# A change to a kernel

A Trainium2 kernel in raw Bass. Each change is traced through the code before it is run; then its result is given, and at the end why.

## The inputs

From the reference program:

~~~python
D_MODEL = 1024
BATCH = 1
SEQ = 256
DEPTH = 2
CTX_LEN = 256
GRID_W = 64
EPS = 1e-6
BR_WIDTH = D_MODEL // 2
N_BRANCH = 3
DA_SUB = 64
DA_VDIM = 2 * DA_SUB
DA_HEADS = BR_WIDTH // DA_VDIM
DA_QK = DA_HEADS * 2 * DA_SUB
BLOCK_Q = 128
ROPE_BASE = 10000.0
ROPE_NF = DA_SUB // 4
HY_WIDTH = BR_WIDTH
HY_SHORT = 3
HY_BANDS = 16
HY_EMB = 1 + 2 * HY_BANDS
HY_HIDDEN = 64
HY_TARGET = 1e-2
HY_FAST_DECAY = 0.3
HY_SLOW_DECAY = 1.5
HY_MIN_DECAY = math.log(HY_TARGET) / HY_SLOW_DECAY
HY_MAX_DECAY = math.log(HY_TARGET) / HY_FAST_DECAY
GM_WIDTH = BR_WIDTH
GM_GROUPS = 8
GM_CHUNK = 128
COL_K = 0
COL_V = COL_K + DA_QK
COL_Q = COL_V + BR_WIDTH
COL_GA = COL_Q + DA_QK
COL_HY = COL_GA + BR_WIDTH
COL_GB = COL_HY + 3 * HY_WIDTH
COL_GM = COL_GB + BR_WIDTH
COL_GC = COL_GM + 2 * GM_WIDTH
COL_MG = COL_GC + BR_WIDTH
COL_END = COL_MG + N_BRANCH * D_MODEL
DEPTH_2 = 1
HEAD_DIM = 64
ROPE_DIM = HEAD_DIM // 4
ROPE_THETA = 500000.0
NORM_EPS = 1e-6
ATTN_SCALE = HEAD_DIM ** -0.5
def setup_inputs(seed=0):
    out = dict(first_inputs(seed))
    for name, value in second_inputs(seed + 1).items():
        if name != "x":
            out[name + "_2"] = value
    return out
def setup_inputs(seed=0):
    import zlib
    import numpy as np
    out = dict(_drawn_inputs(seed))
    spreads = {}
    factors = {'ada_b': 2.77,
     'da_lambda': 6.628,
     'da_subln': 5.5,
     'hy_short_b': 3.892,
     'gm_ln_g': 8.0,
     'gm_ln_b': 8.0,
     'gm_bs': 3.044,
     'nsa_q_gain_2': 6.534,
     'nsa_kc_gain_2': 8.0,
     'nsa_ks_gain_2': 8.0,
     'nsa_kw_gain_2': 8.0,
     'nsa_pe_k_2': 8.0,
     'nsa_pe_v_2': 3.997,
     'moba_q_gain_2': 6.482,
     'moba_k_gain_2': 7.4,
     'g_ple_2': 3.849}
    for name, (base, spread) in spreads.items():
        noise = np.random.default_rng([zlib.crc32(name.encode()), seed]).standard_normal(out[name].shape)
        drawn = base * np.exp(spread * noise) if base else spread * noise
        out[name] = __import__('jax').numpy.asarray(drawn.astype(out[name].dtype))
    for name, factor in factors.items():
        out[name] = (out[name] * factor).astype(out[name].dtype)
    return out
~~~

## The kernel

This version passes the check below. Parts that the changes do not touch are left out, as marked.

~~~python
import math
import numpy as np
import concourse.bass as bass
from concourse import mybir
F32 = mybir.dt.float32
F32R = mybir.dt.float32r
I32 = mybir.dt.int32
ACT = mybir.ActivationFunctionType
ALU = mybir.AluOpType
AXX = mybir.AxisListType.X
P = 128
D = 1024
KT = D // P
TOK = 256
ALL = 2 * TOK
BR = 512
BT = BR // P
HEADS = 4
DEPTH = 2
EPS = 1e-6
RAW = 4
SPLIT = 4
AHEAD = 2
AHEAD_HI = 3
PARTS = (0, 2, 6, 8)
FILL = [1] * 7 + [2], [1] * 8
LN_FILL = [[3, 3, 3, 3], [3, 3]]
EARLY_SEL = 10
KEPT_SEL = 6
CROSS_SUMS = (18, 20, 22, 24, 25, 27, 29, 31)
CROSS_SQ = ((0, 1, 2, 3, 4), (5,), (6, 7), ())
# ... lines 32 to 38 stand in the diff
ROPE = ((0, 3), (3, 6), (6, 8))
D_FF = 2816
FT = D_FF // P
NCMP = 15
NEG = -1e30
TWO_PI = 2.0 * math.pi
MAGIC = 1.5 * 2.0 ** 23
CONST_0 = [("cond", P, KT * 32)]
CONST_A = [("ident", P, P), ("mean_all", P, P), ("eps", P, 1), ("zero", P, 1), ("ones", P, 1), ("mean_col", P, 15 + P),
           ("ada_b0", P, 24), ("ada_b1", P, 24), ("norm_pre0", P, 8), ("norm_pre1", P, 8), ("norm_post0", P, 8), ("norm_post1", P, 8),
           ("subln0", P, 1), ("subln1", P, 1), ("lambda", P, 512)]
CONST_B = [("hy_z", 33, TOK)] + [(f"hy_{n}{l}", r, c) for l in range(DEPTH) for n, r, c in
           (("w1", 33, 64), ("b1", 64, 1), ("w2", 64, 64), ("b2", 64, 1), ("freq", 64, 2), ("sw", P, 48), ("bias", P, 4))] + \
          [("rope", P, ALL), ("perm1", P, P), ("inv_freq", P, 1), ("head_gain", P, 15), ("causal", P, P), ("cmp_add", P, 2 * NCMP),
           ("cmp_any", P, 2), ("cmp_own", 8 * NCMP, 8), ("perm2", P, P), ("head_win", P, 26 + P), ("block_mean", P, P), ("pe_k", P, 16), ("pe_v", P, 16),
           ("g_mix", P, 8), ("g_ffn", P, 8), ("g_ple", P, 8)]
FILTER_COLS = TOK + 64 + 1 + 64 + 1 + 2
QUAD = [(0, 0), (0, 1), (1, 0), (1, 1), (0, 2), (1, 2), (2, 0), (2, 1), (2, 2), (0, 3), (1, 3), (2, 3), (3, 0), (3, 1), (3, 2), (3, 3)] + \
       [(i, k) for k in range(4, KT) for i in (0, 1)] + [(i, k) for i in (2, 3) for k in range(4, KT)]
def pi_parts():
    parts, rest = [], TWO_PI
    for _ in range(3):
        scale = 2.0 ** (8 - math.ceil(math.log2(rest)))
        part = math.floor(rest * scale) / scale
        parts.append(part)
        rest -= part
    return parts + [float(np.float32(rest))]
class Tally:
# ... lines 67 to 184 left out
class Kernel:
# ... lines 186 to 189 left out
    def __init__(self, nc, ins, out):
# ... lines 191 to 197 left out
        M, G = self.M, self.G
# ... lines 199 to 203 left out
    def mark(self, sem, *key):
        self.count[sem] = self.count.get(sem, 0) + 1
        if self.dry:
            assert key not in self.table, key
            self.table[key] = (sem, self.count[sem])
            return None, 1
        assert self.table[key] == (sem, self.count[sem]), key
        return self.sems[sem], 1
    def at(self, *key):
        if self.dry:
            return None, 0
        sem, value = self.table[key]
        return self.sems[sem], value
# ... lines 217 to 222 left out
    def landed(self, name):
        if self.dry:
            return None, 0
        return self.sems["in_" + name], self.table[name]
# ... lines 227 to 233 left out
    def raw_landed(self, t):
        if t < FRONT:
            return self.landed(f"ada{t}")
# ... lines 237 to 246 left out
    def memory(self):
        nc, sb = self.nc, self.sb
        self.G = [nc.alloc_psum_tensor(f"gemm_bank{i}", [P, 512], F32) for i in range(4)]
        self.M = [nc.alloc_psum_tensor(f"misc_bank{i}", [P, 512], F32) for i in range(4)]
# ... lines 251 to 254 left out
        at = nc.sbuf_base
# ... lines 256 to 258 left out
        at = nc.sbuf_base
        self.arena = sb("arena", [P, 24, ALL])
        self.arena_r = nc.alloc_sbuf_tensor_at("arena_r", [P, 24, ALL], F32R, offset=at)
        at = nc.sbuf_base
        self.y = sb("y", [P, 12, ALL])
        self.y_r = nc.alloc_sbuf_tensor_at("y_r", [P, 12, ALL], F32R, offset=at)
        self.tmp = sb("tmp", [P, 5, ALL])
        self.shared = sb("shared", [P, 2048])
        self.stat = sb("stat", [P, 40])
        self.sq_sum = sb("sq_sum", [P, ALL])
# ... lines 269 to 283 left out
        self.const_a = sb("const_a", [P, sum(c for _, _, c in CONST_A)])
        self.const_b = sb("const_b", [P, sum(c for _, _, c in CONST_B)])
        self.c = {}
        for whole, parts in ((self.const_0, CONST_0), (self.const_a, CONST_A), (self.const_b, CONST_B)):
# ... lines 288 to 333 left out
        self.cmp_stat = self.sq_sum[:, 0:32].rearrange("p (s h) -> p s h", s=2)
        self.pair_stat = [self.stat[:, 18 * e:18 * e + 18] for e in range(2)]
# ... lines 336 to 354 left out
    def pe_feature_joined(self, T, bank, hi, lo, begun=None):
        s = 1 if T.kind in ("ffg", "ffu") else 0
        for k in range(KT):
# ... lines 358 to 360 left out
            self.pe.matmul(bank[:, :], hi[:, c], self.hi_lo(k, s), start=(k == 0), stop=False)
            m = self.pe.matmul(bank[:, 0:TOK], lo[:, c], self.hi(k, s), start=False, stop=(k == KT - 1))
# ... lines 363 to 388 left out
    def pe_feature(self, T, bank, hi, lo, begun=None, col=0):
        if T.kind == "wout":
            h_hi, h_lo = ([half[:, k, 0:T.n] for k in range(KT)] for half in (self.mh, self.ml))
        elif T.l:
            h_hi, h_lo = ([half(k, 0) for k in range(KT)] for half in (self.hi, self.lo))
        else:
            h_hi, h_lo = ([half[:, k, 0:T.n] for k in range(KT)] for half in (self.hhi, self.hlo))
        for i in range(KT):
# ... lines 397 to 401 left out
            m = self.three(bank[:, 0:T.n], hi[:, c], lo[:, c], h_hi[k], h_lo[k], i == 0, i == KT - 1)
        return m
    def pe_tiles(self, n):
        for _ in range(n):
            self.pe_tile(self.tiles[self.pe_next])
            self.pe_next += 1
    def pe_tile(self, T):
# ... lines 409 to 416 left out
        if kind == "ada":
# ... lines 418 to 420 left out
            raw, bank = self.raw_tile(T.t), self.ada_bank(T)
# ... lines 422 to 426 left out
            for kk in range(2):
                c = 32 * ((2 * q + kk) % 4)
                m = pe.matmul(bank[c:c + 32, :], self.cond_w[:, 2 * q + kk, :], raw[:, kk * BR:(kk + 1) * BR], start=(q < 2), stop=(q >= 2), tile_position=(0, c))
# ... lines 430 to 508 left out
        if (l, g) in ASIDE:
            b = self.M[3]
            if (l, g) == ASIDE[1]:
                pe.wait_ge(*self.at("turned", *ASIDE[0]))
        else:
            b = self.pe_bank(self.extra["ada", l, g])
        pe.wait_ge(*self.at("rows", l, g))
        for i in range(4):
            m = pe.transpose(b[:, i * P:(i + 1) * P], rows[:, i * P:(i + 1) * P], self.ident)
        m.then_inc(*self.mark("pe_turn", "ada_turn", l, g))
    def ada_bank(self, T):
        return self.M[2] if (T.l, T.j[0]) in ASIDE else self.G[T.use % 4]
    def pe_ff_gate(self, T):
        if T.use >= 4:
            self.pe.wait_ge(*self.at("evac", T.use - 4))
        if T.j == 2:
            self.pe.wait_ge(*self.at("rstd", "g_ffn"))
        return self.M[T.use % 4]
    def pe_sum(self, stage, k, n, first=None, last=None):
        if stage in POOLED:
            if k == KT - 1:
                self.pe_pooled(stage, n)
            return
        first, last = k == 0 if first is None else first, k == KT - 1 if last is None else last
        self.pe.wait_ge(*self.at("sq", stage, k))
        self.pe.matmul(self.sum_bank.get(stage, self.M[0])[:, 0:n], self.c["mean_all"], self.tmp[:, k % 2, 0:n], start=first, stop=last).then_inc(*self.mark("pe_sum", "summed", stage, k))
    def pe_pooled(self, stage, n):
        bank = self.sum_bank.get(stage, self.M[0])[:, 0:n]
        self.pe.wait_ge(*self.at("pooled", stage, KT - 2))
# ... lines 538 to 553 stand in the diff
        pe, c = self.pe, self.c
        hid = self.hid(l)
        if s:
            pe.wait_ge(*self.at("hid", l, 0))
        pe.matmul(self.M[1][0:64, 0:TOK], c[f"hy_w{s + 1}{l}"], hid if s else c["hy_z"], start=True, stop=True).then_inc(*self.mark("pe_filter", "hid_mm", l, s))
    def pe_taps(self, l):
        pe, hid = self.pe, self.hid(l)
        pe.wait_ge(*self.at("hid", l, 1))
        pe.wait_ge(*self.landed(f"hy_w3{l}"))
        for part in range(2):
            for t in range(2):
                if l == 0 and part and t:
                    pe.wait_ge(*self.at("root", "x0", 1))
                pe.matmul(self.tap_bank(l, 2 * part + t)[:, :], hid[:, t::2], self.hy_w3[:, part * BR:(part + 1) * BR], start=True, stop=True).then_inc(*self.mark("pe_filter", "taps_mm", l, 2 * part + t))
    def tap_bank(self, l, i):
        return self.M[i if l else (i + 1) % 4]
    def tap_rows(self, l):
        b = 16 if l else 0
        return self.arena[:, b:b + 4, :], self.arena[:, b + 4:b + 8, :], self.y[:, 0:4, :] if l else self.arena[:, 8:12, :]
    def pe_tap_norm(self, l):
        pe, sq = self.pe, self.tap_rows(l)[1][:, 0, :]
        pe.wait_ge(*self.at("tap_add", l))
        for i in range(BT):
            m = pe.matmul(self.M[l][:, i:i + 1], sq[:, i * P:(i + 1) * P], self.c["ones"], start=True, stop=True)
        m.then_inc(*self.mark("pe_filter", "tap_norm", l))
    def spec_bank(self, l, i):
        if l == 0:
            return self.M[i]
        return self.M[1 + i] if i < 3 else self.G[self.extra["spec", 1] % 4]
    def pe_spec(self, l):
        pe, sd = self.pe, self.tap_rows(l)[2]
        pe.wait_ge(*self.at("tap_root", l))
        pe.wait_ge(*self.at("tap_sd", l))
        pe.wait_ge(*self.landed("dft"))
        for part in range(2):
            for par in range(2):
                if l and part and par:
                    self.pe_bank(self.extra["spec", 1])
                pe.matmul(self.spec_bank(l, 2 * part + par)[:, :], self.dft[:, par, part * P:(part + 1) * P], sd[:, 2 * part + par, :], start=True, stop=True).then_inc(*self.mark("pe_filter", "spec_mm", l, 2 * part + par))
    def pe_front(self):
        pe = self.pe
# ... lines 595 to 604 stand in the diff
    def pe_quad(self):
        pe, n = self.pe, 0
        tiles = self.tiles[FRONT:FRONT + 4]
        for step, (i, k) in enumerate(QUAD):
            T = tiles[i]
            s, c = T.t % SPLIT, slice(k * P, (k + 1) * P)
            if k == 0:
                pe.wait_ge(*self.at("tile_lo", T.t))
                self.pe_bank(T.use)
            if k == n:
                pe.wait_ge(*self.at("h", T.l, k))
                n += 1
            m = self.three(self.G[T.use % 4][:, 0:T.n], self.whi[:, s, c], self.wlo[:, s, c], self.hhi[:, k, 0:T.n], self.hlo[:, k, 0:T.n], k == 0, k == KT - 1)
            if k == KT - 1:
                m.then_inc(*self.mark("tile_used", "used", T.t))
            if step in QUAD_ADA:
                self.pe_tiles(2)
            elif step == QUAD_HIDDEN:
                self.pe_hidden(0, 1)
            elif step in QUAD_TURN:
                self.pe_turn(*ASIDE[QUAD_TURN.index(step)])
        assert self.pe_next == FRONT
        self.pe_next += 4
    def rows(self, l, g):
        return self.front_rows if (l, g) in self.FRONT_GROUPS else self.late_rows
    def half(self, s):
        return slice(s * TOK, (s + 1) * TOK)
    def pe_cross_sum(self, s, k):
        self.pe.wait_ge(*self.at("sq", ("res", 0, s), k))
        self.pe.matmul(self.M[0][:, self.half(s)], self.c["mean_all"], self.tmp[:, k % 2, self.half(s)], start=(k == 0), stop=(k == KT - 1)).then_inc(*self.mark("pe_sum", "summed", ("res", 0, s), k))
# ... lines 635 to 659 left out
    def pe_cross_step(self, T, k, side):
        w, s = slice(k * P, (k + 1) * P), T.t % SPLIT
        return self.three(self.G[T.use % 4][:, self.half(side)], self.whi[:, s, w], self.wlo[:, s, w], self.hi(k, side), self.lo(k, side), k == 0, k == KT - 1)
# ... lines 663 to 670 left out
    def pe_first(self):
# ... lines 672 to 678 left out
        self.pe.wait_ge(*self.landed("const_b"))
# ... lines 680 to 766 left out
    def pe_conv(self, l):
# ... lines 768 to 771 left out
        pe.wait_ge(*self.landed("idft"))
# ... lines 773 to 797 left out
    def pe_gmlp(self, l):
        pe, ntt = self.pe, 2 if l else 4
        vt = self.arena[:, 20:24, :]
        for t in range(ntt):
# ... lines 802 to 805 left out
            if t == 0:
                pe.wait_ge(*self.landed(f"gm_ws{l}"))
                pe.wait_ge(*self.at("conv_y", l, 0 if l else 1, BT - 1))
            for j in range(BT):
                for g in range(2):
                    half = slice(g * 64, g * 64 + 64)
                    m = pe.matmul(self.M[t][half, j * P:(j + 1) * P], vt[:, t, j * P + g * 64:j * P + g * 64 + 64], self.gm_ws[:, 2 * j + g, :], start=True, stop=True, tile_position=(0, g * 64))
            m.then_inc(*self.mark("pe_gmlp", "mix", l, t))
    def pe_block1(self, l):
# ... lines 815 to 831 left out
        for o in range(KT):
# ... lines 833 to 837 left out
            if o:
                self.pe_sum(("out", l), o - 1, n)
# ... lines 840 to 845 left out
        self.pe_sum(("out", l), KT - 1, n)
# ... lines 847 to 852 left out
        for k in range(KT):
            self.pe_sum(("res", l), k, n)
# ... lines 855 to 922 left out
    def pe_pair_values(self, p):
        i, j = divmod(p, 4)
        pe, mm, bank, n = self.pe, self.pe.matmul, self.pair_banks[p % 2][0], i + 1
# ... lines 926 to 929 left out
        for ab, o in enumerate(halves):
            h = 2 * j + ab
            mm(bank[o, 0:P], self.vc_blocks[:, h // 4, h % 4, :], self.PTc[:, i, :], start=True, stop=False)
        for kind in range(2):
            for kt in range(n):
                for ab, o in enumerate(halves):
                    b, c = self.region(p, ab, kind)
                    mm(bank[o, 0:P], self.VS[:, kt, kind * P + ab * 64:kind * P + ab * 64 + 64], self.PT[:, b, c + kt * P:c + (kt + 1) * P], start=False, stop=(kind == 1 and kt == i))
        for kt in range(n):
            for ab, o in enumerate(halves):
                (b, c), hd = self.region(p, ab, 2), (2 * j + ab) * 64
                m = mm(bank[o, P:2 * P], self.VM[:, kt, hd:hd + 64], self.PT[:, b, c + kt * P:c + (kt + 1) * P], start=(kt == 0), stop=(kt == i))
        m.then_inc(*self.mark("pe_att2", "pv2", p))
    def pe_block2(self):
        pe, mm = self.pe, self.pe.matmul
        b = self.M[1]
        pe.wait_ge(*self.landed("head_spread"))
        pe.wait_ge(*self.landed("ck_w2"))
        pe.wait_ge(*self.landed("cv_w2"))
# ... lines 949 to 1007 left out
        for o in range(KT):
            self.pe_tiles(1)
            if o:
                self.pe_sum("g_ffn", o - 1, TOK)
        self.pe_tiles(1)
        self.pe_sum("g_ffn", KT - 1, TOK)
        self.pe_tiles(2 * FT - 1 + FT)
        self.pe_tiles(1)
        for i in range(3):
            self.pe_sum("g_ple", i, TOK)
        self.pe_tiles(1)
        for i in range(3, 7):
            self.pe_sum("g_ple", i, TOK)
# ... lines 1021 to 1023 left out
        self.pe_sum("g_ple", 7, TOK)
# ... lines 1025 to 1040 left out
    def act_sq(self, stage, k, n, src):
        if k >= 2:
            self.act.wait_ge(*(self.at("pooled", stage, max(1, k - 2)) if stage in POOLED else self.at("summed", stage, k - 2)))
        return self.act.activation(self.tmp[:, k % 2, 0:n], src, ACT.Square)
    def act_root(self, stage, n):
        self.act.wait_ge(*self.at("summed", stage, KT - 1))
        self.act.activation(self.tmp[:, 2, 0:n], self.sum_bank.get(stage, self.M[0])[:, 0:n], ACT.Sqrt, bias=self.c["eps"]).then_inc(*self.mark("act_root", "root", stage))
# ... lines 1048 to 1061 left out
    def act_tile(self, T):
# ... lines 1063 to 1099 left out
        elif kind == "hy":
            act.wait_ge(*self.at("used", T.t))
            act.activation(self.arena[:, j, 0:n], b[:, 0:n], ACT.Identity, bias=self.sw[l][:, j, 3:4], scale=self.sw[l][:, j, 1:2]).then_inc(*self.mark("act_hy", "hy_mid", l, j))
# ... lines 1103 to 1125 left out
        elif kind == "wout":
            act.wait_ge(*self.at("used", T.t))
            act.wait_ge(*self.at("mod_gate", l))
            for s in range(n // TOK):
                t = slice(s * TOK, (s + 1) * TOK)
                act.activation(self.branch_out(j, s), b[:, t], ACT.Identity, bias=self.c["zero"], scale=self.mods[l][:, 16 + j, s:s + 1])
            self.act_sq(("out", l), j, n, b[:, 0:n]).then_inc(*self.mark("act_evac", "evac", T.use))
            self.also("sq", ("out", l), j)
        elif kind == "head":
# ... lines 1135 to 1137 left out
            act.activation(self.Z[:, self.SLOTS[j], :], b[:, 0:TOK], ACT.Identity, bias=self.c["zero"], scale=self.c["head_gain"][:, j:j + 1]).then_inc(*self.mark("act_head", "head_z", j))
# ... lines 1139 to 1152 left out
        elif kind == "wout2":
            if j >= 2:
                act.wait_ge(*self.at("pooled", "g_ffn", max(1, j - 2)))
            act.wait_ge(*self.at("evac", T.use))
            act.activation(self.tmp[:, j % 2, 0:TOK], self.x[:, j, 0:TOK], ACT.Square).then_inc(*self.mark("act_sq", "sq", "g_ffn", j))
# ... lines 1158 to 1167 left out
        elif kind == "ffu":
            th = self.tmp[:, T.use % 2, TOK:ALL]
            act.wait_ge(*self.at("used", T.t))
            act.activation(self.tmp[:, 3 + T.use % 2, TOK:ALL], b[:, TOK:ALL], ACT.Copy).then_inc(*self.mark("act_ffn", "ffu_low", j))
            act.wait_ge(*self.at("ffn_mul", j))
            act.activation(self.ah[:, j, :], th, ACT.Copy, scale=0.5).then_inc(*self.mark("act_ffn", "ffn_hi", j))
        elif kind == "pgate":
            act.wait_ge(*self.at("evac", T.use))
            act.activation(self.y[:, j, 0:TOK], self.y[:, j, 0:TOK], ACT.Tanh, scale=0.5).then_inc(*self.mark("act_ple", "ple_tanh", j))
    def act_merged(self, l, k, n):
        self.act.activation(self.mh[:, k, 0:n], self.y[:, k, 0:n], ACT.Copy, scale=0.5).then_inc(*self.mark("act_half", "merged_hi", l, k))
    def kept(self, k):
        return self.arena[:, k if k < KT else k + 8, TOK:ALL]
    def act_hidden(self, l, s):
        self.act.wait_ge(*self.at("hid_arg", l, s))
        self.act.activation(self.hid(l), self.tmp[0:64, 3, TOK:ALL], ACT.Sin).then_inc(*self.mark("act_filter", "hid", l, s))
    def act_tap_sq(self, l):
        act, (taps, sq, _) = self.act, self.tap_rows(l)
        act.wait_ge(*self.at("taps", l))
        for n in range(4):
            act.activation(sq[:, n, :], taps[:, n, :], ACT.Square).then_inc(*self.mark("act_filter", "tap_sq", l, n))
    def act_tap_root(self, l):
        self.act.wait_ge(*self.at("tap_norm", l))
        self.act.activation(self.hy_rs[:], self.M[l][:, 0:BT], ACT.Sqrt, bias=self.c["zero"]).then_inc(*self.mark("act_filter", "tap_root", l))
    def act_kern(self, l, part):
        self.act.wait_ge(*self.at("spec_mm", l, 2 * part + 1))
        self.act.activation(self.odd[:, part, :], self.spec_bank(l, 2 * part + 1)[:, :], ACT.Copy).then_inc(*self.mark("act_filter", "kern_odd", l, part))
        if l and part == 1:
# ... lines 1196 to 1215 stand in the diff
    def act_first(self):
        self.act_tiles(1, split=False)
        self.act_tiles(3)
        self.act_tap_sq(0)
        self.act_tiles(2)
        self.act_tap_root(0)
        self.act_tiles(1)
        for part in range(2):
            self.act_kern(0, part)
        self.act_tiles(1)
        self.act.wait_ge(*self.landed("const_b"))
    def act_exps(self, l, u):
        nkeys, c = self.units(l)[u][0][2], 10 * (u % 2)
        self.act.wait_ge(*self.at("maxima", l, u))
        for m in range(2):
            self.act.activation(self.tmp[:, m, 0:nkeys], self.M[m][:, 0:nkeys], ACT.Exp, bias=self.stat[:, c + 2 + m:c + 3 + m], scale=0.125, accum_out=self.stat[:, c + 4 + m:c + 5 + m]).then_inc(*self.mark("act_exp", "exp", l, u, m))
    def act_attention(self, l):
        act, units = self.act, self.units(l)
        n = len(units)
        self.act_exps(l, 0)
        self.act_tiles(1)
        for u in range(n):
            (q_off, k_off, nkeys), h, i = units[u]
            nkt = nkeys // P
            if l:
                self.act_tiles(FILL[0][u])
            elif u % 2 == 0:
                self.act_hi()
# ... lines 1244 to 1261 left out
        act.activation(self.tmp[:, 2, 0:P], self.M[0][:, 0:P], ACT.Sqrt, bias=self.c["eps"]).then_inc(*self.mark("act_att", "head_root", l))
    def act_conv(self, l):
# ... lines 1264 to 1266 left out
            act.wait_ge(*self.at("u_turned", l, i))
            act.activation(self.arena[:, 12 + i, :], self.M[i][:, :], ACT.Copy).then_inc(*self.mark("act_conv", "ut", l, i))
        self.act_tiles(1)
        for c in range(BT):
            act.activation(self.y[:, 4 + c, 0:seqs * TOK], self.arena[:, 4 + c, 0:seqs * TOK], ACT.Identity, bias=self.c["zero"], scale=self.c[f"hy_bias{l}"][:, c:c + 1]).then_inc(*self.mark("act_conv", "biased", l, c))
        for s in range(seqs):
            for part in range(2):
                act.wait_ge(*self.at("fwd", l, s, part, 1))
                if s:
                    act.wait_ge(*self.at("split", l, s - 1, part))
                act.activation(self.odd[:, part, :], self.M[2 * part + 1][:, :], ACT.Copy).then_inc(*self.mark("act_conv", "odd", l, s, part))
            self.act_tiles(4 if l else 2)
            if s + 1 < seqs:
                self.act_tiles(1)
    def ln_moments(self, ntt):
        return self.stat[:, 20:20 + 2 * ntt].rearrange("p (t v) -> p t v", v=2), self.stat[:, 28:28 + ntt]
    def act_gmlp(self, l):
        act, ntt = self.act, 2 if l else 4
        moments, roots = self.ln_moments(ntt)
        if l == 0:
            self.act_hi()
        act.wait_ge(*self.at("ln_var", l, ntt - 1))
        act.activation(roots, moments[:, :, 1], ACT.Sqrt, bias=self.c["eps"]).then_inc(*self.mark("act_gmlp", "ln_root", l))
        for t in range(ntt - 1):
            self.act_tiles(LN_FILL[l][t])
        if l == 0:
            self.act_tiles(1, split=False)
        self.act_tiles(LN_FILL[l][-1] - (l == 0))
    def act_h(self):
# ... lines 1296 to 1301 stand in the diff
                    self.act.activation(self.lam_e[l][:, 0:2], self.lam_e[l][:, 0:2], ACT.Exp).then_inc(*self.mark("act_mod", "lam_exp", l))
                self.act_tiles(4, split=False)
            if k % 2:
                self.act_h_sum(k)
            self.act.wait_ge(*self.at("h_sum", 0, k))
            t = self.tmp[:, (0, 1, 3, 4)[k % 4], :]
            self.act.activation(self.hhi[:, k, :], t, ACT.Copy).then_inc(*self.mark("act_half", "h_hi", 0, k))
            if k in (1, 2):
                self.act_hi()
    def act_h_sum(self, k):
        act, t = self.act, self.tmp[:, (0, 1, 3, 4)[k % 4], :]
        act.wait_ge(*self.at("normed", k))
        act.wait_ge(*self.at("mod" if k >= KT // 2 else "mod_begun", 0))
        if k >= 4:
            act.wait_ge(*self.at("h", 0, k - 4))
        for s in range(2):
            c = slice(s * TOK, (s + 1) * TOK)
            m = act.activation(t[:, c], self.arena[:, 12 + k, c], ACT.Identity, scale=self.modA[:, k, s:s + 1], bias=self.mods[0][:, k, s:s + 1])
        m.then_inc(*self.mark("act_h", "h_sum", 0, k))
    def act_hn(self, gain):
        for k in range(KT):
            self.act.wait_ge(*self.at("hn_sum", gain, k))
            self.act.activation(self.hi(k, 0), self.tmp[:, (0, 1, 3, 4)[k % 4], 0:TOK], ACT.Copy).then_inc(*self.mark("act_half", "hn_hi", gain, k))
    def act_cross_sq(self, s, k):
        self.act.wait_ge(*self.at("x_new", 0, s, k))
        if k >= 2:
            self.act.wait_ge(*self.at("summed", ("res", 0, s), k - 2))
        self.act.activation(self.tmp[:, k % 2, self.half(s)], self.x[:, k, self.half(s)], ACT.Square).then_inc(*self.mark("act_sq", "sq", ("res", 0, s), k))
    def act_cross_root(self, stage, s):
        self.act.activation(self.tmp[:, 2, self.half(s)], self.M[0][:, self.half(s)], ACT.Sqrt, bias=self.c["eps"]).then_inc(*self.mark("act_root", "root", stage, s))
    def act_cross_h(self, s):
        for k in range(KT):
            self.act.wait_ge(*self.at("h_sum", 1, s, k))
            self.act.activation(self.hi(k, s), self.tmp[:, (0, 1, 3, 4)[k % 4], self.half(s)], ACT.Identity, bias=self.mods[1][:, k, s:s + 1]).then_inc(*self.mark("act_half", "h_hi", 1, s, k))
    def act_cross(self):
        act = self.act
        act.wait_ge(*self.at("summed", ("out", 0), KT - 1))
        for s in range(2):
            self.act_cross_root(("out", 0), s)
# ... lines 1341 to 1346 left out
        act.wait_ge(*self.at("summed", ("res", 0, 0), KT - 1))
        self.act_cross_root(("res", 0), 0)
# ... lines 1349 to 1354 left out
        act.wait_ge(*self.at("summed", ("res", 0, 1), KT - 1))
        self.act_cross_root(("res", 0), 1)
        self.act_cross_h(1)
    def act_block1(self, l):
# ... lines 1359 to 1381 left out
        for o in range(KT):
            if o == 5 - 4 * l:
                act.activation(self.stat[:, 38:39], self.c["eps"], ACT.Sqrt, bias=self.c["zero"])
            self.act_tiles(3 if l == 0 and o in WOUT_ADA else 1)
            if l == 0 and o in (1, 3):
                self.act_hidden(1, o // 2)
# ... lines 1388 to 1393 left out
        for k in range(KT):
            act.wait_ge(*self.at("x_new", l, k))
            self.act_sq(("res", l), k, n, self.x[:, k, 0:n]).then_inc(*self.mark("act_sq", "sq", ("res", l), k))
# ... lines 1397 to 1419 left out
    def act_pair_exps(self, p):
        i, j = divmod(p, 4)
        act, st = self.act, self.pair_stat[p % 2]
        for ab in range(2):
            act.wait_ge(*self.at("maxima2", p, ab))
            for kind in range(3):
                c = 3 * ab + kind
                m = act.activation(self.E[:, ab, kind, 0:P * (i + 1)], self.score(p, ab, kind), ACT.Exp, bias=st[:, c:c + 1], scale=self.factor[:, i, j, ab, kind:kind + 1], accum_out=st[:, 6 + c:7 + c])
# ... lines 1428 to 1432 left out
    def act_block2(self):
# ... lines 1434 to 1456 left out
        act.activation(self.hr, self.M[0][0:32, 0:TOK], ACT.Sqrt, bias=self.c["eps"][0:32, :])
        act.activation(kc_r, b[:, 0:NCMP], ACT.Sqrt, bias=self.c["eps"]).then_inc(*self.mark("act_head", "hr_root"))
# ... lines 1459 to 1478 left out
        act.wait_ge(*self.landed("ple"))
        act.activation(self.ph, self.ple, ACT.Copy).then_inc(*self.mark("act_half", "ple_hi"))
        self.act_tiles(FT)
        for i, o in enumerate(self.DORDER):
            act.wait_ge(*self.at("dacc", o))
            act.activation(self.hi(o, 0), self.x[:, o, 0:TOK], ACT.Copy, scale=self.c["g_ple"][:, o:o + 1]).then_inc(*self.mark("act_half", "hn_hi", "g_ple", o))
            self.act_sq("g_ple", i, TOK, self.x[:, o, 0:TOK]).then_inc(*self.mark("act_sq", "sq", "g_ple", i))
# ... lines 1486 to 1489 left out
    def scalar_program(self):
# ... lines 1491 to 1494 left out
        act.dma_start(self.const_a[:], ins["const_a"]).then_inc(*self.landing("const_a"))
        act.wait_ge(*self.landed("const_0"))
# ... lines 1497 to 1506 left out
    def dve_rstd(self, stage, n):
        self.dve.wait_ge(*self.at("root", stage))
# ... lines 1509 to 1522 left out
    def dve_tile(self, T):
# ... lines 1524 to 1540 left out
        elif kind == "sel":
            br, pair, o = j
            th, acc = self.tmp[:, T.use % 2, 0:n], self.y[:, 2 * pair + o, 0:n]
            dve.wait_ge(*self.at("sel_tanh", T.use))
            if br == 0:
                dve.scalar_tensor_tensor(acc, th, 1.0, b[:, 0:n], ALU.add, ALU.mult).then_inc(*self.mark("dve_evac", "evac", T.use))
            else:
                self.own(dve.scalar_tensor_tensor(th, th, 1.0, b[:, 0:n], ALU.add, ALU.mult))
                dve.tensor_tensor(acc, acc, th, ALU.add).then_inc(*self.mark("dve_evac", "evac", T.use))
            if br == 2 and 2 * pair + o:
                self.dve_merged(l, 2 * pair + o - 1, n)
        elif kind == "term" and l and 4 * j[0] + j[1] < KEPT_SEL:
            dve.wait_ge(*self.at("used", T.t))
            for o in range(2):
                k = 2 * j[1] + o
                acc, th, term = self.y[:, k, 0:n], self.kept(KT * j[0] + k), self.G[(T.use + o) % 4][:, 0:n]
                if j[0] == 0:
                    dve.scalar_tensor_tensor(acc, th, 1.0, term, ALU.add, ALU.mult).then_inc(*self.mark("dve_evac", "evac", T.use + o))
                else:
                    self.own(dve.scalar_tensor_tensor(th, th, 1.0, term, ALU.add, ALU.mult))
                    dve.tensor_tensor(acc, acc, th, ALU.add).then_inc(*self.mark("dve_evac", "evac", T.use + o))
# ... lines 1562 to 1580 left out
                    dve.scalar_tensor_tensor(self.lo(k, 0), self.acc2[:, k, :], 0.5, self.hi(k, 0).bitcast(F32), ALU.mult, ALU.subtract).then_inc(*self.mark("dve_half", "merged", 2, k))
# ... lines 1582 to 1613 left out
        self.dve.scalar_tensor_tensor(self.ml[:, k, 0:n], self.y[:, k, 0:n], 0.5, self.mh[:, k, 0:n].bitcast(F32), ALU.mult, ALU.subtract).then_inc(*self.mark("dve_half", "merged", l, k))
# ... lines 1615 to 1622 left out
        self.dve.scalar_tensor_tensor(self.al[:, f, :], th, 0.5, self.ah[:, f, :].bitcast(F32), ALU.mult, ALU.subtract).then_inc(*self.mark("dve_half", "ffn_lo", f))
    def dve_half(self, gain, k, s):
        self.dve.wait_ge(*self.at("hn_hi", gain, k))
        self.dve.scalar_tensor_tensor(self.lo(k, s), self.x[:, k, 0:TOK], self.c[gain][:, k:k + 1], self.hi(k, s).bitcast(F32), ALU.mult, ALU.subtract).then_inc(*self.mark("dve_half", "hn", gain, k))
    def dve_turned(self, l, g):
        aside = (l, g) in ASIDE
        bank = self.M[3] if aside else self.G[self.extra["ada", l, g] % 4]
        self.dve.wait_ge(*self.at("ada_turn", l, g))
        strips = bank[:, :].rearrange("p (m q s) -> p m s q", m=4, q=4)[:, :, 0:2, :]
# ... lines 1632 to 1649 left out
    def dve_hidden(self, l, s):
        v, c = self.dve, self.c
        arg, k = self.tmp[0:64, 3, TOK:ALL], self.tmp[0:64, 4, 0:TOK]
        v.wait_ge(*self.at("hid_mm", l, s))
        self.own(v.tensor_scalar(arg, self.M[1][0:64, 0:TOK], c[f"hy_b{s + 1}{l}"], c[f"hy_freq{l}"][:, s:s + 1], ALU.add, ALU.mult))
        self.dve_sine(arg, k).then_inc(*self.mark("dve_filter", "hid_arg", l, s))
    def dve_taps(self, l):
        v, a = self.dve, self.tap_rows(l)[0]
        v.wait_ge(*self.landed(f"hy_decay{l}"))
        for i in (2, 0, 1, 3):
            v.wait_ge(*self.at("taps_mm", l, i))
            m = v.tensor_tensor(a[:, i, :], self.tap_bank(l, i)[:, :], self.decay[:, i % 2, :], ALU.mult)
            if i == 2:
                self.own(m)
                v.memset(a[0:1, 2, :], 0.0)
        m.then_inc(*self.mark("dve_filter", "taps", l))
    def dve_tap_add(self, l):
        v, sq = self.dve, self.tap_rows(l)[1]
        v.wait_ge(*self.at("tap_sq", l, 3))
        self.own(v.tensor_tensor(sq[:, 0:2, :], sq[:, 0:2, :], sq[:, 2:4, :], ALU.add))
        v.tensor_tensor(sq[:, 0, :], sq[:, 0, :], sq[:, 1, :], ALU.add).then_inc(*self.mark("dve_filter", "tap_add", l))
    def dve_tap_rs(self, l):
        self.dve.wait_ge(*self.at("tap_root", l))
        self.dve.reciprocal(self.hy_rs[:], self.hy_rs[:]).then_inc(*self.mark("dve_filter", "hy_rs", l))
    def dve_tap_sd(self, l):
        v, (a, _, sd) = self.dve, self.tap_rows(l)
        v.wait_ge(*self.at("taps", l))
        v.tensor_tensor(sd[:, 0:2, :], a[:, 0:2, :], a[:, 2:4, :], ALU.add)
        v.tensor_tensor(sd[:, 2:4, :], a[:, 0:2, :], a[:, 2:4, :], ALU.subtract).then_inc(*self.mark("dve_filter", "tap_sd", l))
    def dve_kern(self, l):
        v = self.dve
        for part, k in enumerate((self.kre, self.kim)):
            even, odd = self.spec_bank(l, 2 * part)[:, :], self.odd[:, part, :]
            v.wait_ge(*self.at("spec_mm", l, 2 * part))
            v.wait_ge(*self.at("kern_odd", l, part))
            v.tensor_tensor(k[:, 0, :], even, odd, ALU.add)
            if part:
                m = v.scalar_tensor_tensor(k[:, 1, :], even, -1.0, odd, ALU.mult, ALU.add)
# ... lines 1688 to 1709 stand in the diff
        v.wait_ge(*self.landed("ctx"))
        self.dve_normed(0, 2)
        self.dve_tiles(FRONT, split=False)
        self.dve_turned(0, 2)
        self.dve_mod_half(0)
        self.dve_next = FRONT
    def dve_lambdas(self):
        v = self.dve
        for l in range(DEPTH):
            v.wait_ge(*self.at("lam_exp", l))
            e = self.lam_e[l]
            self.own(v.tensor_tensor(e[:, 2:3], e[:, 1:2], e[:, 0:1], ALU.subtract))
            v.tensor_scalar(e[:, 3:4], e[:, 2:3], -(0.8 - 0.6 * math.exp(-0.3 * l)), None, ALU.add).then_inc(*self.mark("dve_mod", "lam", l))
    def dve_first(self):
        self.dve_tiles(2, split=False)
        self.dve_tiles(1)
        self.dve_taps(0)
        self.dve_tiles(1)
        self.dve_tap_sd(0)
        self.dve_tiles(1)
        self.dve_tap_add(0)
        self.dve_tap_rs(0)
        self.dve.wait_ge(*self.landed("const_b"))
    def dve_trig(self, i, part):
        v, arg, k = self.dve, self.tmp[:, 3, 0:TOK], self.tmp[:, 4, 0:TOK]
        if part == 0:
            v.wait_ge(*(self.at("trig", 0) if i else self.landed("pos")))
            self.own(v.tensor_copy(k, self.pos[:]))
# ... lines 1738 to 1749 left out
    def dve_maxima(self, l, u):
        v, nkeys, c, st = self.dve, self.units(l)[u][0][2], 10 * (u % 2), self.stat
# ... lines 1752 to 1755 left out
    def dve_attention(self, l):
        v, st, units = self.dve, self.stat, self.units(l)
# ... lines 1758 to 1856 left out
    def dve_gmlp(self, l):
        v, st, ntt, early = self.dve, self.stat, 2 if l else 4, 1 if l else 2
# ... lines 1859 to 1868 left out
        for name in ("ln_g", "ln_b", "gm_bs"):
            v.wait_ge(*self.landed(f"{name}{l}"))
# ... lines 1871 to 1900 left out
    def dve_mod_half(self, part):
        v, mod = self.dve, self.mods[0]
        half = slice(4 * part, 4 * part + 4)
        shift_scale = mod[:, 0:16, :].rearrange("p (a k) s -> p a k s", a=2)[:, :, half, :]
        bias = self.c["ada_b0"][:, 0:16].rearrange("p (a k) -> p a k", a=2)[:, :, half].unsqueeze(3).broadcast_to([P, 2, 4, 2])
        for g in (part, 2 + part):
            v.wait_ge(*(self.at("turned", 0, g) if (0, g) in ASIDE else self.at("evac", self.extra["ada", 0, g])))
        self.own(v.tensor_tensor(shift_scale, shift_scale, bias, ALU.add))
        gain = self.both("norm_pre0", 8)[:, half, :]
        v.scalar_tensor_tensor(self.modA[:, half, :], mod[:, 8 + 4 * part:12 + 4 * part, :], 1.0, gain, ALU.add, ALU.mult).then_inc(*self.mark("dve_mod", "mod" if part else "mod_begun", 0))
    def dve_mod_gate(self, l):
        v, mod, b = self.dve, self.mods[l], self.both(f"ada_b{l}", 24)
        v.wait_ge(*self.at("evac", self.extra["ada", l, 5]))
        self.own(v.tensor_tensor(mod[:, 16:24, :], mod[:, 16:24, :], b[:, 16:24, :], ALU.add))
        v.tensor_tensor(mod[:, 16:24, :], mod[:, 16:24, :], self.both(f"norm_post{l}", 8), ALU.mult).then_inc(*self.mark("dve_mod", "mod_gate", l))
    def dve_h_sum(self, k):
        v, mod, A, t = self.dve, self.mods[0], self.modA, self.tmp[:, (0, 1, 3, 4)[k % 4], :]
        v.wait_ge(*self.at("mod" if k >= KT // 2 else "mod_begun", 0))
        v.wait_ge(*self.at("normed", k))
        for s in range(2):
            c = slice(s * TOK, (s + 1) * TOK)
            m = v.tensor_scalar(t[:, c], self.arena[:, 12 + k, c], A[:, k, s:s + 1], mod[:, k, s:s + 1], ALU.mult, ALU.add)
        m.then_inc(*self.mark("dve_h", "h_sum", 0, k))
    def dve_h_lo(self, k):
        v = self.dve
        v.wait_ge(*self.at("h_hi", 0, k))
        v.tensor_tensor(self.hlo[:, k, :], self.tmp[:, (0, 1, 3, 4)[k % 4], :], self.hhi[:, k, :].bitcast(F32), ALU.subtract).then_inc(*self.mark("dve_half", "h", 0, k))
    def dve_h(self):
        v = self.dve
        self.dve_h_sum(0)
        self.dve_lo()
        self.dve_h_lo(0)
        self.dve_normed(2, 3)
        self.dve_h_sum(2)
        self.dve_h_lo(1)
        self.dve_lo()
        self.dve_normed(3, 4)
        self.dve_h_lo(2)
        self.dve_lo()
# ... lines 1940 to 1950 stand in the diff
        self.dve_h_lo(4)
        v.wait_ge(*self.at("hid", 0, 1))
        self.dve_h_sum(6)
        for k in range(5, KT):
            self.dve_h_lo(k)
        self.dve_lambdas()
    def dve_hn(self, gain):
        v, slots = self.dve, (0, 1, 3, 4)
        self.dve_rstd({"g_mix": ("res", 1)}.get(gain, gain), TOK)
        for k in range(KT + 1):
            if k < KT:
                t = self.tmp[:, slots[k % 4], 0:TOK]
                v.scalar_tensor_tensor(t, self.x[:, k, 0:TOK], self.c[gain][:, k:k + 1], self.tmp[:, 2, 0:TOK], ALU.mult, ALU.mult).then_inc(*self.mark("dve_h", "hn_sum", gain, k))
            if k:
                q = k - 1
                v.wait_ge(*self.at("hn_hi", gain, q))
                v.tensor_tensor(self.lo(q, 0), self.tmp[:, slots[q % 4], 0:TOK], self.hi(q, 0).bitcast(F32), ALU.subtract).then_inc(*self.mark("dve_half", "hn", gain, q))
    def dve_cross_rstd(self, stage, s):
        r = self.tmp[:, 2, self.half(s)]
        self.dve.wait_ge(*self.at("root", stage, s))
        self.dve.reciprocal(r, r).then_inc(*self.mark("dve_rstd", "rstd", stage, s))
        self.dve.wait_ge(*self.at("rstd", stage, s))
    def dve_cross_new(self, s, k):
        v, c = self.dve, self.half(s)
        out, x = self.branch_out(k, s), self.x[:, k, c]
        self.own(v.tensor_tensor(out, out, self.tmp[:, 2, c], ALU.mult))
        v.tensor_tensor(x, x, out, ALU.add).then_inc(*self.mark("dve_x", "x_new", 0, s, k))
    def dve_cross_h(self, s):
        v, c, mod = self.dve, self.half(s), self.mods[1]
# ... lines 1980 to 1985 left out
                v.scalar_tensor_tensor(self.lo(q, s), self.tmp[:, (0, 1, 3, 4)[q % 4], c], mod[:, q, s:s + 1], self.hi(q, s).bitcast(F32), ALU.add, ALU.subtract).then_inc(*self.mark("dve_half", "h", 1, s, q))
# ... lines 1987 to 2004 left out
    def dve_block1(self, l):
# ... lines 2006 to 2034 left out
        for o in range(KT):
            self.dve_tiles(3 if l == 0 and o in WOUT_ADA else 1)
            if l == 0 and o in (0, 2):
                self.dve_hidden(1, o // 2)
# ... lines 2039 to 2054 left out
    def dve_compress(self, which):
        v, pe_t = self.dve, self.c[f"pe_{which}"]
        v.wait_ge(*self.at("cmp_pair", which))
        for g in range(2):
            for half in range(2):
                jj = slice(8 * half, 8 * half + 8)
                blocks = self.cmp_pair[:, g, 8 * half:8 * half + 8 * NCMP].rearrange("p (n b) -> p b n", b=8)
# ... lines 2062 to 2120 left out
        self.dve.scalar_tensor_tensor(self.halves[:, j:j + 5:4, ALL + TOK:2 * ALL], self.Y[:, :, j, :], 1.0, self.halves[:, j:j + 5:4, ALL:ALL + TOK].bitcast(F32), ALU.mult, ALU.subtract).then_inc(*self.mark("dve_half", "att_lo", j))
# ... lines 2122 to 2209 left out
        v.scalar_tensor_tensor(self.pl, self.ple, 1.0, self.ph.bitcast(F32), ALU.mult, ALU.subtract).then_inc(*self.mark("dve_half", "ple_lo"))
# ... lines 2211 to 2240 left out
    def pool_sums(self, stage, n):
        pool, acc = self.pool, self.sq_sum[:, 0:n]
        pool.wait_ge(*self.at("sq", stage, 0))
        for k in range(1, KT - 1):
            pool.wait_ge(*self.at("sq", stage, k))
            if k > 1:
                pool.wait_ge(*self.at("pooled", stage, k - 1))
            pool.tensor_tensor(acc, self.tmp[:, 0, 0:n] if k == 1 else acc, self.tmp[:, k % 2, 0:n], ALU.add).then_inc(*self.mark("pool_sum", "pooled", stage, k))
# ... lines 2249 to 2276 left out
    def sync_program(self):
# ... lines 2278 to 2290 left out
        for g in range(3):
            sp.wait_ge(*self.landed(f"out{g}"))
# ... lines 2293 to 2318 left out
def _layout(i):
# ... lines 2320 to 2431 left out
    def rotation(half, width, rotated):
        m = np.zeros((P, P), f)
        for x in range(P):
            if x % 64 < rotated:
                if x % width < half:
                    m[x + half, x] = -1.0
                else:
                    m[x - half, x] = 1.0
# ... lines 2440 to 2463 left out
    for n in range(14):
        for half in range(2):
            sp[2 * n + half, n, half * 64:half * 64 + 64] = 1.0
    a["head_win"], a["head_spread"] = win, sp
    a["block_mean"] = np.kron(np.eye(2, dtype=f), np.full((64, 64), 1.0 / 64, f))
    a["mean_all"], a["eps"], a["zero"], a["ones"] = np.full((P, P), 1.0 / D, f), np.full((P, 1), EPS, f), np.zeros((P, 1), f), np.ones((P, 1), f)
    a["mean_col"] = np.zeros((P, 15 + P), f)
    a["mean_col"][:, 15] = 1.0 / P
    for whole, parts in (("const_0", CONST_0), ("const_a", CONST_A), ("const_b", CONST_B)):
        packed, at = np.zeros((P, sum(c for _, _, c in parts)), f), 0
# ... lines 2474 to 2489 left out
~~~

## The check

Each version is built for the chip and then run in the instruction-level simulator with its race detector on. The run must end, and the outputs must be finite and agree with the reference within bounds. A version can fail by a data race, a semaphore race, a deadlock, NaN or inf, wrong values, a read of memory that it has not written, or a refusal by the build. The simulator fills memory that was never written with NaN and refuses most reads of bytes that still belong to an earlier tile.

## Change 1, to the kernel above

~~~diff
--- before.py
+++ after.py
@@ -32,7 +32,7 @@
 CROSS_KEYS = ((0, 0), (1, 0), (2, 0), (0, 1), (1, 1), (3, 0), (2, 1), (3, 1))
 FRONT_ADA = (0, 2, 1, 3)
 ASIDE = ((0, 1), (0, 3))
-QUAD_ADA, QUAD_TURN, QUAD_HIDDEN = (2, 5, 8, 11), (7, 13), 4
+QUAD_ADA, QUAD_TURN, QUAD_HIDDEN = (1, 3, 6, 8), (5, 10), 9
 FRONT = 4 * len(FRONT_ADA)
 LANDINGS = 8
 WOUT_ADA = {0: (4, (0, 1)), 1: (4, (2, 3)), 3: (5, (0, 1)), 4: (5, (2, 3))}
@@ -538,16 +538,14 @@
         self.pe.matmul(bank, self.c["mean_all"], self.sq_sum[:, 0:n], start=True, stop=False)
         self.pe.wait_ge(*self.at("sq", stage, KT - 1))
         self.pe.matmul(bank, self.c["mean_all"], self.tmp[:, (KT - 1) % 2, 0:n], start=False, stop=True).then_inc(*self.mark("pe_sum", "summed", stage, KT - 1))
-    def pe_first_sum(self, k):
-        self.pe.wait_ge(*self.at("sq", "x0", 0, k))
-        self.pe.matmul(self.M[0][:, self.half(0)], self.c["mean_all"], self.tmp[:, k % 2, self.half(0)], start=(k == 0), stop=(k == KT - 1)).then_inc(*self.mark("pe_sum", "summed", "x0", 0, k))
-    def pe_first_pooled(self):
-        pe, bank = self.pe, self.M[0][:, self.half(1)]
-        pe.wait_ge(*self.at("root", "x0", 0))
-        pe.wait_ge(*self.at("pooled", "x0", KT - 2))
-        pe.matmul(bank, self.c["mean_all"], self.sq_sum[:, self.half(1)], start=True, stop=False)
-        pe.wait_ge(*self.at("sq", "x0", 1, KT - 1))
-        pe.matmul(bank, self.c["mean_all"], self.tmp[:, (KT - 1) % 2, self.half(1)], start=False, stop=True).then_inc(*self.mark("pe_sum", "summed", "x0", 1, KT - 1))
+    def pe_first_pooled(self, s):
+        pe, bank = self.pe, self.M[0][:, self.half(s)]
+        if s:
+            pe.wait_ge(*self.at("root", "x0", 0))
+        pe.wait_ge(*self.at("pooled", "x0", s, KT - 2))
+        pe.matmul(bank, self.c["mean_all"], self.sq_sum[:, self.half(s)], start=True, stop=False)
+        pe.wait_ge(*self.at("sq", "x0", s, KT - 1))
+        pe.matmul(bank, self.c["mean_all"], self.tmp[:, (KT - 1) % 2, self.half(s)], start=False, stop=True).then_inc(*self.mark("pe_sum", "summed", "x0", s, KT - 1))
     def hid(self, l):
         return self.tmp[0:64, 3, 0:TOK] if l else self.y[0:64, 0, 0:TOK]
     def pe_hidden(self, l, s):
@@ -595,10 +593,10 @@
         pe.wait_ge(*self.landed("const_h"))
         self.pe_hidden(0, 0)
         pe.wait_ge(*self.landed("const_a"))
-        for k in range(KT):
-            self.pe_first_sum(k)
-        self.pe_tiles(5)
-        self.pe_first_pooled()
+        self.pe_tiles(2)
+        self.pe_first_pooled(0)
+        self.pe_tiles(3)
+        self.pe_first_pooled(1)
         self.pe_turn(0, 0)
         self.pe_tiles(3)
         self.pe_turn(0, 2)
@@ -1196,20 +1194,22 @@
             self.also("evac", self.extra["spec", 1])
     def act_front(self):
         act = self.act
-        act.wait_ge(*self.landed("const_a"))
-        act.activation(self.stat[:, 38:39], self.c["eps"], ACT.Sqrt, bias=self.c["zero"])
         act.wait_ge(*self.at("cond_silu"))
         for s in range(2):
             act.wait_ge(*self.landed(("x", "ctx")[s]))
             for k in range(KT):
                 if k >= 2:
-                    act.wait_ge(*(self.at("pooled", "x0", max(1, k - 2)) if s else self.at("summed", "x0", 0, k - 2)))
+                    act.wait_ge(*self.at("pooled", "x0", s, max(1, k - 2)))
                 act.activation(self.tmp[:, k % 2, self.half(s)], self.x[:, k, self.half(s)], ACT.Square).then_inc(*self.mark("act_sq", "sq", "x0", s, k))
-            if s:
+            if s == 0:
+                act.wait_ge(*self.landed("const_a"))
+                act.activation(self.stat[:, 38:39], self.c["eps"], ACT.Sqrt, bias=self.c["zero"])
+            else:
+                act.wait_ge(*self.at("summed", "x0", 0, KT - 1))
+                self.act_cross_root("x0", 0)
                 self.act_tiles(4, split=False)
-            act.wait_ge(*self.at("summed", "x0", s, KT - 1))
-            self.act_cross_root("x0", s)
-        self.act_hidden(0, 0)
+                act.wait_ge(*self.at("summed", "x0", 1, KT - 1))
+                self.act_cross_root("x0", 1)
         self.act_tiles(4, split=False)
         for _ in range(AHEAD + FRONT):
             self.act_hi()
@@ -1296,6 +1296,7 @@
         for k in range(KT):
             if k == KT // 2:
                 self.act_tiles(4, split=False)
+                self.act_hidden(0, 0)
                 self.act_hidden(0, 1)
                 for l in range(DEPTH):
                     self.act.wait_ge(*self.at("lam_sum", l))
@@ -1688,22 +1689,22 @@
             else:
                 m = v.tensor_tensor(k[:, 1, :], even, odd, ALU.subtract)
             m.then_inc(*self.mark("dve_filter", "kern", l, part))
-    def dve_sums(self):
-        v, acc = self.dve, self.sq_sum[:, self.half(1)]
-        v.wait_ge(*self.at("sq", "x0", 1, 0))
+    def dve_sums(self, s):
+        v, acc = self.dve, self.sq_sum[:, self.half(s)]
+        v.wait_ge(*self.at("sq", "x0", s, 0))
         for k in range(1, KT - 1):
-            v.wait_ge(*self.at("sq", "x0", 1, k))
+            v.wait_ge(*self.at("sq", "x0", s, k))
             if k > 1:
-                v.wait_ge(*self.at("pooled", "x0", k - 1))
-            v.tensor_tensor(acc, self.tmp[:, 0, self.half(1)] if k == 1 else acc, self.tmp[:, k % 2, self.half(1)], ALU.add).then_inc(*self.mark("dve_sum", "pooled", "x0", k))
+                v.wait_ge(*self.at("pooled", "x0", s, k - 1))
+            v.tensor_tensor(acc, self.tmp[:, 0, self.half(s)] if k == 1 else acc, self.tmp[:, k % 2, self.half(s)], ALU.add).then_inc(*self.mark("dve_sum", "pooled", "x0", s, k))
     def dve_normed(self, a, b):
         for k in range(a, b):
             self.dve.tensor_tensor(self.arena[:, 12 + k, :], self.x[:, k, :], self.tmp[:, 2, :], ALU.mult).then_inc(*self.mark("dve_x", "normed", k))
     def dve_front(self):
         v = self.dve
-        self.dve_hidden(0, 0)
+        self.dve_sums(0)
+        self.dve_sums(1)
         self.dve_cross_rstd("x0", 0)
-        self.dve_sums()
         self.dve_cross_rstd("x0", 1)
         self.dve_turned(0, 0)
         v.wait_ge(*self.landed("x"))
@@ -1940,11 +1941,12 @@
         self.dve_h_lo(3)
         self.dve_lo()
         self.dve_normed(4, 8)
-        self.dve_hidden(0, 1)
+        self.dve_hidden(0, 0)
         v.wait_ge(*self.landed("const_a"))
         for l in range(DEPTH):
             self.dve_lambda(l)
         self.dve_turned(0, 1)
+        self.dve_hidden(0, 1)
         self.dve_turned(0, 3)
         self.dve_mod_half(1)
         self.dve_h_sum(4)
~~~

### Trace

**Step 1. Hunks in order.**
- Constants: `QUAD_ADA` becomes (1, 3, 6, 8), `QUAD_TURN` (5, 10), `QUAD_HIDDEN` 9. These place PE work on M[1], M[2], M[3] in `pe_quad`.
- `pe_first_sum` goes; `pe_first_pooled(s)` serves both halves: M[0], `sq_sum`, `tmp` slot 1, keys `("pooled","x0",s,6)`.
- `pe_front`: two ada tiles, pooled(0), three tiles, pooled(1).
- `act_front`: the `const_a` wait moves behind the first squares; both halves wait on `pooled`; root 0 follows the second squares; `act_hidden(0, 0)` leaves.
- `act_h`: `act_hidden(0, 0)` enters at k == 4.
- `dve_sums(s)`: both halves; `dve_front` loses `dve_hidden(0, 0)` and runs both sums before rstd 0.
- `dve_h`: `dve_hidden(0, 0)` after `dve_normed(4, 8)`; `dve_hidden(0, 1)` after `dve_turned(0, 1)`.

**Step 2. Can ACT overwrite a square before DVE has added it?** For s=0, k=0 and 1 fill slots 0 and 1 of `half(0)`. DVE at k=1 waits sq 1, adds both slots into `acc` and marks pooled 1. ACT k=2 (slot 0) and k=3 (slot 1) wait pooled 1. k=4 (slot 0) waits pooled 2, which read slot 0. k=6 waits pooled 4, k=7 waits pooled 5, the reader of sq 5 in slot 1. The range ends at k=6, the value `KT - 2` that PE awaits. Sq 7 goes to PE directly. `self.at("pooled", "x0", s, max(1, k - 2))` closes the reuse. For s=1 the columns are the other half, so its first two unwaited writes meet no old reader.

**Step 3. Is the running sum ordered on DVE itself?** Its engine page says consecutive ops are not safe for read-after-write without a semaphore. From k=2, `v.wait_ge(*self.at("pooled", "x0", s, k - 1))` stands before each add. The k=1 add takes `tmp` slots only. `dve_sums(1)` uses other columns of `sq_sum`, so PE may still be reading half 0. Ordered.

**Step 4. Do key and count bookkeeping still hold?** `mark` requires unique keys; adding s makes the twelve pooled marks distinct. All are incremented by DVE on `dve_sum`, in order. `("summed","x0",0,7)` and `(...,1,7)` are marked once each. No printed line still uses the removed keys `("summed","x0",0,k<7)` or `("pooled","x0",k)`. The left-out lines cannot be checked.

**Step 5. M[0]: do two groups or two engines clash?** Pooled(0) writes columns 0..255 with `start=True`, then accumulates. ACT reads them after summed 0. Pooled(1)'s `start=True` clears bits over the whole bank, but not data, as the Trainium skill's PSUM page states; half 0's group is finished. It also must not write while ACT reads: `if s: pe.wait_ge(*self.at("root", "x0", 0))` closes that. ACT's read for root 1 waits summed 1. The later tap write into M[0] waits root x0 1.

**Step 6. Does the front form a cycle?** PE: hidden(0,0), tiles 0-1, pooled(0), tiles 2-4, pooled(1), turn. ACT: squares 0, `const_a`, squares 1, summed 0, root 0, four ada tiles, summed 1, root 1. DVE: sums 0, sums 1, rstd 0, rstd 1. Pooled(1) needs root 0, which precedes ACT's tiles. Root 0 needs pooled(0), which needs only sums 0, sq 7 and two tiles. Squares 1 need DVE sums 1, which need no PE. ACT's four tiles need PE tiles 0-3, issued before pooled(1). No cycle in the printed waits; the ada tile's own waits are left out.

**Step 7. Are constants landed?** ACT reads `eps` for the warm-up and the roots after its `const_a` wait. Squares take no tile from `const_a`. PE waits `const_a` before `mean_all`. DVE's first `const_a` reader, `dve_mod_half(0)`, comes after root waits, and ACT had waited `const_a` before those roots. Dropping the DVE hidden from the front drops a wait on `hid_mm`; the moved `dve_hidden(0, 0)` still begins with it, and PE had waited `const_h`.

**Step 8. M[1] now keeps hidden(0,0) much longer. Does anything write it?** Between the front and the quad: sums use M[0], aside ada M[2], aside turns M[3], other ada groups and tiles G. The next M[1] writer is `pe_hidden(0, 1)` at step 9, behind `self.at("hid", l, 0)`. That follows ACT's Sin, which follows `hid_arg`, which follows DVE's M[1] read. Ordered.

**Step 9. `tmp` slots 3 and 4 in `dve_h`.** `dve_hidden` writes slot 3 columns 256..511 and slot 4 columns 0..255 on 64 partitions. Slots 3 and 4 last held h 2 and h 3. ACT read both before h_hi(3), and `dve_h_lo(3)` waited h_hi(3); DVE's own readers precede the `normed(4, 8)` ops. ACT then reads the argument for Sin. `dve_hidden(0, 1)` overwrites it only after hid_mm(0,1), which PE issues after hid(0,0). So that write is ordered behind Sin. `dve_h_sum(6)` waits hid(0,1); `act_h_sum(7)` writes slot 4 after ACT's own `act_hidden(0, 1)`, which waited `hid_arg`.

**Step 10. `y[0:64, 0, 0:TOK]`.** Sin(0,0) writes it, PE reads it at step 9, and Sin(0,1) overwrites after hid_arg(0,1), hence after hid_mm(0,1). The first write is later than before and is still the first reader's source.

**Step 11. The quad by hand.** FRONT_ADA is (0, 2, 1, 3), so tiles 8-11 are group (0,1) and 12-15 are (0,3). Steps 1 and 3 run four tiles, step 5 turns (0,1), steps 6 and 8 run four tiles, step 10 turns (0,3). Eight tiles bring `pe_next` to 16; the assertion holds. The three sets are disjoint, so the `elif` chain skips nothing. Step 9 is (0,3), waiting h 3; h 4 is first needed at step 16.

**Step 12. Does the hidden chain deadlock against the turns?** DVE: h_lo(3), normed, hidden(0,0), lambdas, turned(0,1), hidden(0,1), turned(0,3), mod, h 4. ACT at k=4: group (0,1) tiles, hid(0,0), hid(0,1), lam_exp, group (0,3) tiles. PE steps 1 and 3 need h 0 and h 1; ACT's first group follows; step 5 gets its rows; DVE gets turned(0,1). PE steps 6 and 8 reuse M[2], which can only depend on group (0,1)'s evacuation, already ahead of hid(0,0) on ACT. Step 6 needs tile 18's low half and step 12 tile 19's; four `dve_lo` calls stand before `dve_normed(4, 8)`. Step 9 gets hid(0,0), DVE then does hidden(0,1), ACT goes on to group (0,3), step 10 gets its rows and `turned(0,1)`, and DVE finishes mod and h 4. The order on all three engines agrees. The placement of the old hidden before `turned(0,1)` would have met PE's step 5 first as well; nothing waits backwards.

**Step 13. Do results change?** Half 0's sum of squares is added in fp32 on DVE before the mean matmul, as half 1's already was. Only rounding order differs. `tmp` slot 1 half 0, read by PE for sq 7, is overwritten by `act_h_sum(1)`, after ACT waited summed 0.

**Step 14. Weighing.** No fault is found. The riskiest new access is DVE's second argument write into `tmp` slot 3 while ACT's first Sin may be reading; it closes through `pe.wait_ge(*self.at("hid", l, 0))` before hid_mm(0,1). What remains is left-out code: waits of the ada tiles, `dve_lambda`, and where the row buffers lie. The forecast is that the version passes.

Verdict before the run: it passes the check (chance of passing: 86 in 100).

### Result

The version failed with a data race.

~~~text
RaceCondition: Single-core race (core 0)
WRITE(tmp) without proper synchronization with prior op READ(tmp) which is DVE instruction #33, but this WRITE is only synchronized with DVE instructions through #32.
Prior Instruction I-11638 : DVE TensorTensor wait:S[act_half]>=3 out=[dt.float32r@halves_set+2560:[[8192, 128], [1, 512]]] in=[dt.float32@tmp_set+1536:[[2560, 128], [1, 512]], dt.float32@halves_set+2048:[[8192, 128], [1, 512]]] op=AluOpType.subtract  update:S[dve_half]++1
Current Instruction I-11650 : DVE TensorScalarPtr wait:S[pe_filter]>=1 out=[dt.float32@tmp_set+1792:[[2560, 64], [1, 256]]] in=[dt.float32@misc_bank1_set:[[512, 64], [1, 256]], dt.float32@const_b_set+320:[[1914, 64], [1, 1]], dt.float32@const_b_set+386:[[1914, 64], [1, 1]]] op0=AluOpType.add reverse0=False op1=AluOpType.mult reverse1=False apply_transpose=False is_tensor_scalar_addr=False is_scalar_tensor_tensor=False is_tensor_tensor_scan=False negate_second_output=False  update:S[dve_own]++1
~~~

## Trying a fix

Prior I-11638, DVE instruction #33, reads `tmp` from 1536, slot 3, and waits act_half>=3: it is `dve_h_lo(2)`. Current I-11650 writes 1792, slot 3 columns 256..511, after pe_filter>=1: the first argument write of `dve_hidden(0, 0)`, whose DVE coverage ends at #32. The old occupant, `dve_hidden(0, 1)`, waited for a product PE issued after quad step 4, `(0, 2)`, which had waited for h 2. Moving `self.dve_hidden(0, 0)` there replaced that with front `hid_mm`, which covers no h read. Step 9 took DVE program order as enough. The repair needs a DVE completion wait after both low-half reads. Placing it at the call leaves the other hidden calls alone; `dve_hidden(0, 1)` is covered through Sin and PE.

~~~diff
--- before.py
+++ after.py
@@ -1942,4 +1942,5 @@
         self.dve_lo()
         self.dve_normed(4, 8)
+        v.wait_ge(*self.at("h", 0, 3))
         self.dve_hidden(0, 0)
         v.wait_ge(*self.landed("const_a"))
~~~

The wait names the completion of `dve_h_lo(3)`, issued earlier on DVE, so it also covers `dve_h_lo(2)` and the readers of slots 3 and 4 before the argument and sine writes. It adds no mark, changes no count and cannot form a cycle, since its increment lies behind it in DVE order. A second fault may still hide in the left-out lambda, sine or row-buffer code, where the new order of the hidden calls meets older accesses. Chance of passing: 85 in 100.

The patched version passed the check.

The run confirms that a wait on `h` 3 closes the reported pair and that no second fault shows; the patched version was not run on a chip. The patch cures the fault and keeps the whole change. "both low-half reads" asks too much of the first argument write: slot 3 needs only `h` 2. The chosen mark also names the slot 4 reader, a DVE instruction issued before the four `normed` ops.

## Why change 1 failed

The rule is the check's: a VectorE write must be ordered by a semaphore wait or an explicit drain behind an earlier VectorE read of the same bytes, and program order does not count. On a chip harm is unlikely: VectorE's queue is FIFO, and at least five ops lie between, `dve_h_lo(3)` and the four `normed` ops, besides what the left-out `dve_lo` issues. The Trainium skill's VectorE page says one intervening op removes its measured stale read-after-write; this is a write-after-read.

The trace in hindsight. Step 9 went wrong. It held slot 3 safe because "DVE's own readers precede the `normed(4, 8)` ops", taking program order on one engine for completion. Step 3 had demanded a semaphore for DVE's own read-after-write, but step 9 did not extend that demand to a write after a read.

The printed code showed it: between `dve_h_lo(2)` and the moved call no printed wait follows from mark `h` 2. `dve_h_lo(3)` waits `h_hi` 3, whose printed chain through ACT reaches back only to `normed` 3, issued before `dve_h_lo(2)`.

Step 7 saw that the moved call "still begins with" `hid_mm`, yet did not ask what that wait had ordered for the old occupant. Step 14 therefore named the wrong riskiest access, the second argument write, which the `hid` wait does close.

To carry over. When a call moves to a new place on VectorE, list the last readers on that same engine of each scratch slot it overwrites, and find a semaphore wait that follows from each reader's own mark or from a later mark of that engine, or an explicit drain behind the reader. A wait whose increment does not follow from a reader, as the front `hid_mm` here, does not order that reader.
